# A change to a kernel

A Trainium2 kernel in raw Bass. Each change is traced through the code before it is run; then its result is given, and at the end why.

## The inputs

From the reference program:

~~~python
D_MODEL = 2048
BATCH = 1
SEQ = 512
DEPTH = 1
CHUNK = 64
ATT_HEADS = 16
ATT_KV_HEADS = 4
ATT_GROUP = ATT_HEADS // ATT_KV_HEADS
ATT_HEAD_DIM = 64
ATT_Q_WIDTH = ATT_HEADS * ATT_HEAD_DIM
ATT_KV_WIDTH = ATT_KV_HEADS * ATT_HEAD_DIM
WINDOW = 128
WINDOW_CHUNKS = WINDOW // CHUNK
HG_HEADS = 8
HG_KEY_DIM = 128
HG_VAL_DIM = 128
HG_K_WIDTH = HG_HEADS * HG_KEY_DIM
HG_V_WIDTH = HG_HEADS * HG_VAL_DIM
D_FF = 5504
CONV_WIDTH = 3
N_MOD = 6
EPS = 1e-6
IN_SPLIT_SIZES = (ATT_Q_WIDTH, ATT_KV_WIDTH, ATT_KV_WIDTH, HG_K_WIDTH, HG_K_WIDTH, HG_V_WIDTH, HG_V_WIDTH, D_MODEL, D_MODEL)
IN_WIDTH = ATT_Q_WIDTH + 2 * ATT_KV_WIDTH + 2 * HG_K_WIDTH + 2 * HG_V_WIDTH + 2 * D_MODEL
kernel_name = 'hybrid_swa_sink_hgrn2_convffn_block'
_drawn_inputs = setup_inputs
def setup_inputs(seed: int = 0) -> dict:
    key = jax.random.key(seed)
    ks = jax.random.split(key, 20)
    f32 = jnp.float32
    def dense(k, shape, fan_in):
        return jax.random.normal(k, shape, f32) * fan_in ** -0.5
    def gain(k, shape):
        return 1.0 + 0.02 * jax.random.normal(k, shape, f32)
    return {
        'x': jax.random.normal(ks[0], (BATCH, SEQ, D_MODEL), f32),
        'c': jax.random.normal(ks[1], (BATCH, D_MODEL), f32),
        'w_mod': dense(ks[2], (DEPTH, D_MODEL, N_MOD * D_MODEL), D_MODEL),
        'b_mod': 0.02 * jax.random.normal(ks[3], (DEPTH, N_MOD * D_MODEL), f32),
        'pre_mix_norm': gain(ks[4], (DEPTH, D_MODEL)),
        'w_in': dense(ks[5], (DEPTH, D_MODEL, IN_WIDTH), D_MODEL),
        'attn_sinks': jax.random.normal(ks[6], (DEPTH, ATT_HEADS), f32),
        'hg_lower_bounds': 0.1 * jax.random.normal(ks[7], (DEPTH + 1, HG_K_WIDTH), f32),
        'hg_out_norm': gain(ks[8], (DEPTH, HG_V_WIDTH)),
        'w_branch_a': dense(ks[9], (DEPTH, ATT_Q_WIDTH, D_MODEL), ATT_Q_WIDTH),
        'w_branch_b': dense(ks[10], (DEPTH, HG_V_WIDTH, D_MODEL), HG_V_WIDTH),
        'w_out': dense(ks[11], (DEPTH, D_MODEL, D_MODEL), D_MODEL),
        'post_mix_norm': gain(ks[12], (DEPTH, D_MODEL)),
        'pre_ffn_norm': gain(ks[13], (DEPTH, D_MODEL)),
        'w_ffn_up': dense(ks[14], (DEPTH, D_MODEL, 2 * D_FF), D_MODEL),
        'ffn_conv_w': dense(ks[15], (DEPTH, CONV_WIDTH, D_FF), CONV_WIDTH),
        'ffn_conv_b': 0.02 * jax.random.normal(ks[16], (DEPTH, D_FF), f32),
        'w_ffn_down': dense(ks[17], (DEPTH, D_FF, D_MODEL), D_FF),
        'post_ffn_norm': gain(ks[18], (DEPTH, D_MODEL)),
    }
def setup_inputs(seed=0):
    import zlib
    import numpy as np
    out = dict(_drawn_inputs(seed))
    spreads = {}
    factors = {'pre_mix_norm': 4.715,
     'hg_lower_bounds': 8.0,
     'hg_out_norm': 6.868,
     'post_mix_norm': 5.176,
     'pre_ffn_norm': 13.019,
     'ffn_conv_b': 44.198,
     'post_ffn_norm': 71.17}
    for name, (base, spread) in spreads.items():
        noise = np.random.default_rng([zlib.crc32(name.encode()), seed]).standard_normal(out[name].shape)
        drawn = base * np.exp(spread * noise) if base else spread * noise
        out[name] = jnp.asarray(drawn.astype(out[name].dtype))
    for name, factor in factors.items():
        out[name] = (out[name] * factor).astype(out[name].dtype)
    return out
~~~

## The kernel

This version passes the check below. Parts that the changes do not touch are left out, as marked.

~~~python
from contextlib import ExitStack
import numpy as np
import concourse.bass as bass
from concourse import mybir
F32 = mybir.dt.float32
F32R = mybir.dt.float32r
I32 = mybir.dt.int32
ALU = mybir.AluOpType
ACT = mybir.ActivationFunctionType
AX = mybir.AxisListType
ds = bass.ds
P = 128
T = 512
D = 2048
KT = D // P
TT = T // P
# ... lines 17 to 19 left out
DFF = 5504
FB = DFF // P
# ... lines 22 to 26 left out
SPL = 2
PIECE = 1024
# ... lines 29 to 33 left out
HEAD_PIECES = 2 * len(BLOCKS)
P1 = KV_PIECES
P2 = P1 + HEADS * HEAD_PIECES
PAIR_PIECES = 12
P3 = P2 + KT // 2 * PAIR_PIECES
P4 = P3 + 32
P5 = P4 + 4 * FB
END = P5 + 2 * FB
# ... lines 42 to 44 left out
N2 = N1 + HEADS * HEAD_PIECES
N3 = N2 + KT // 2 * (PAIR_PIECES + PAIR_MODS)
N4 = N3 + 32
N5 = N4 + 4 * FB
ORD = 15
# ... lines 50 to 55 stand in the diff
                ("kv", 4), ("g", 0), ("kv", 5), ("iq", 2),
                ("kv", 6), ("kv", 7), ("iq", 3), ("q", 1), ("f", 1), ("g", 1)]
LOAD_AFTER = {9: 0, 11: 1, 14: 2, 20: 3, 23: 4, 26: 5, 30: 6, 38: 7, 42: 8, 45: 9, 48: 10, 52: 11, 55: 12, 58: 13, 61: 14}
SPLIT_AFTER = {12: 0, 14: 1, 17: 2, 24: 3, 27: 4, 30: 5, 34: 6, 43: 7, 46: 8, 49: 9, 52: 10, 56: 11, 59: 12, 62: 13}
SUM_BEFORE = {2: 2, 3: 3, 4: 4, 6: 5, 9: 6, 11: 7}
def block_kernel(nc, x, c, w_mod, b_mod, pre_mix_norm, w_in, attn_sinks, hg_lower_bounds, hg_out_norm,
# ... lines 62 to 66 left out
    w_mod_t, w_in_t, w_out_t, w_up_t, w_down_t = kp(w_mod), kp(w_in), kp(w_out), kp(w_ffn_up), kp(w_ffn_down)
# ... lines 68 to 73 left out
    with ExitStack() as ctx:
        sb = lambda name, shape, dt=F32: ctx.enter_context(nc.sbuf_tensor(name, shape, dt))
        sem_names = []
        def sem(name):
            sem_names.append(name)
            return ctx.enter_context(nc.semaphore(name))
# ... lines 80 to 82 left out
                assert sum(4 * int(np.prod(shape[1:])) for _, shape, _ in s) <= kib * 1024
                with ExitStack() as inner:
                    got.append({n: inner.enter_context(nc.sbuf_tensor(n, shape, dt)) for n, shape, dt in s})
            ctx.enter_context(nc.sbuf_tensor(f"region_{sem_names and len(sem_names)}_{kib}", [P, kib * 256], F32))
            return got
# ... lines 88 to 94 stand in the diff
        h_hi, h_lo = RH[0]["h_hi"], RH[0]["h_lo"]
        x_again, gain1 = RH[1]["x_again"], RH[1]["gain1"]
        y2, x2_again = RH[2]["y2"], RH[2]["x2_again"]
        RO = layouts(
            96,
            [("x_in", [P, TT, D], F32), ("xT", [P, KT, T], F32), ("square_junk", [P, D], F32),
             ("vec_rows", [P, 4, P], F32), ("partial", [P, 3, T], F32), ("mods_low", [P, 4, 2, T], F32)],
            [("kvT", [P, 4, T], F32), ("v_nat", [P, TT, 4 * CHUNK], F32)],
            [("o_raw", [P, 2 * HEADS, T], F32),
             ("kcur", [P, 2, T], F32), ("vcur", [P, TT, P], F32), ("prob", [P, 2, TT, 256], F32),
             ("probT", [P, 2, TT, P], F32), ("qa", [P, T], F32), ("iraw", [P, T], F32), ("qh", [P, T], F32),
             ("zf", [P, T], F32), ("gh", [P, T], F32), ("key", [P, T], F32), ("cum", [P, T], F32),
             ("ex", [P, T], F32), ("rx", [P, T], F32), ("vn", [P, TT, P], F32), ("kdn", [P, TT, P], F32),
             ("dif", [P, 2, T], F32), ("eb", [P, T], F32), ("qb", [P, T], F32), ("S", [P, T], F32),
             ("state", [P, NCH, P], F32), ("xlev", [P, 2, T], F32), ("keep", [P, T], F32),
             ("lev_mask", [P, 6, CHUNK], F32), ("dist", [P, 192], F32), ("band", [P, 192], F32),
# ... lines 111 to 117 stand in the diff
        partial = RO[0]["partial"]
        MODS_SLOTS = ([RH[3]["mods_hi"][:, i] for i in range(2)] + [RH[3]["mods_lo"][:, i] for i in range(2)]
                      + [RO[0]["mods_low"][:, i] for i in range(4)])
        kvT, v_nat = RO[1]["kvT"], RO[1]["v_nat"]
        L = RO[2]
        o_raw, kcur, vcur, prob, probT = (L[n] for n in ("o_raw", "kcur", "vcur", "prob", "probT"))
        qa, iraw, qh, zf, gh, key, cum = (L[n] for n in ("qa", "iraw", "qh", "zf", "gh", "key", "cum"))
        ex, rx, vn, kdn, dif, eb, qb, S = (L[n] for n in ("ex", "rx", "vn", "kdn", "dif", "eb", "qb", "S"))
        state, xlev, keep, lev_mask = (L[n] for n in ("state", "xlev", "keep", "lev_mask"))
        dist, band, bias_t = (L[n] for n in ("dist", "band", "bias_t"))
# ... lines 128 to 134 stand in the diff
        w_lo = [sb(f"w_lo{i}", [P, PIECE], F32R) for i in range(SPL)]
        START_HI = w_hi + [RO[7]["start_hi"][:, i] for i in range(2)]
        START_LO = w_lo + [RO[7]["start_lo"][:, i] for i in range(2)]
# ... lines 138 to 145 stand in the diff
            [("small", [P, 4, T], F32)],
            [("a_lo", [P, 2, T], F32R), ("a_hi", [P, 2, T], F32R)])
        small = RS[0]["small"]
# ... lines 149 to 154 stand in the diff
        modc = sb("modc", [P, 6 * KT])
        csil = sb("csil", [P, KT])
        a1 = sb("a1", [P, 2, KT])
        gcol = sb("gcol", [P, 2, KT])
        lbc = sb("lbc", [P, 6, HEADS])
# ... lines 160 to 162 left out
        eps_c = st[:, 0:1]
        ssq = st[:, 4:8]
        rms = st[:, 8:12]
        ssg = st[:, 16:32]
# ... lines 167 to 169 left out
        ssq2 = st[:, 56:60]
# ... lines 171 to 173 left out
        bound_c, hgn_c, convb_c = vec[:, 1, 48:64], vec[:, 1, 64:72], vec[:, 1, 72:72 + FB]
        tap_c = [vec[:, 2, 0:FB], vec[:, 2, FB:2 * FB], vec[:, 3, 0:FB]]
        ps = lambda name, shape: ctx.enter_context(nc.psum_tensor(name, shape, F32))
        A = [ps(f"acc_bank{i}", [P, T]) for i in range(3)]
        SC = ps("two_banks", [P, 2 * T])
        SC0, SC1 = SC[:, 0:T], SC[:, T:2 * T]
        TA, TB, PB = ps("bank_ta", [P, T]), ps("bank_tb", [P, T]), ps("bank_pb", [P, T])
# ... lines 181 to 187 stand in the diff
        multiplied = sem("multiplied")
        mod_ops = sem("mod_ops")
        mod_landed = [sem(f"mod_landed{i}") for i in range(MODS_IN)]
        vec0_landed, vec_landed, x_landed = sem("vec0_landed"), sem("vec_landed"), [sem(f"x_landed{i}") for i in range(TT)]
        consts_ready, pool_order = sem("consts_ready"), sem("pool_order")
        setup_dve = sem("setup_dve")
        vec_turned, vec_ready = sem("vec_turned"), sem("vec_ready")
        c_exp = sem("c_exp")
        ssq_ready, root_ready, rms_ready, xn_ready = sem("ssq_ready"), sem("root_ready"), sem("rms_ready"), sem("xn_ready")
        x_turned, xT_ready = sem("x_turned"), sem("xT_ready")
        mod_summed, mod_taken, cols_ready = sem("mod_summed"), sem("mod_taken"), sem("cols_ready")
        hx_ready, hh_ready, h_ready = sem("hx_ready"), sem("hh_ready"), sem("h_ready")
        bounds_exp, bounds_ready, bounds_in = sem("bounds_exp"), sem("bounds_ready"), sem("bounds_in")
        kv_out, v_turned, v_ready, k_stored, v_stored = (sem(n) for n in ("kv_out", "v_turned", "v_ready", "k_stored", "v_stored"))
        part_out, iq_landed = sem("part_out"), sem("iq_landed")
        temps_ready = sem("temps_ready")
# ... lines 204 to 209 left out
        E = {n: sem(n) for n in names}
        dif_ready = sem("dif_ready")
        fac_ready = sem("fac_ready")
        xl_ready = sem("xl_ready")
        lev_done = sem("lev_done")
        lev_masked, lev_kept = sem("lev_masked"), sem("lev_kept")
        d_order = sem("d_order")
        o_hi_ready, o_split = sem("o_hi_ready"), sem("o_split")
        gate_ready, ga_used, merged_ready = sem("gate_ready"), sem("ga_used"), sem("merged_ready")
# ... lines 219 to 225 stand in the diff
        gain2_landed, x2b_landed = sem("gain2_landed"), sem("x2b_landed")
        ah_ready, al_ready = sem("ah_ready"), sem("al_ready")
        y_done, y2_out, y2_sq = sem("y_done"), sem("y2_out"), sem("y2_sq")
        y_sum, y_root, out_ready, out_stored = (sem(n) for n in ("y_sum", "y_root", "out_ready", "out_stored"))
        def both(v, e):
# ... lines 231 to 258 left out
        def _(sp):
            last = [None] * RAW
            def load(n, it, kind, idx, idx_per, src, looped=()):
                slot = n % RAW
                if not isinstance(src, bass.AP):
                    build, start = src
                    src = build(start)
                if last[slot] is not None:
                    sp.wait_ge(*last[slot])
                for s, v in looped:
                    sp.wait_ge(s, v)
                kt = src.shape[1]
                dst = raw[slot][:, PIECE - kt * src.shape[2]:].rearrange("p (k n) -> p k n", k=kt)
                sp.dma_start(dst, src).then_inc(landed[slot], 16)
                if kind == "w":
                    last[slot] = (lo_ready, idx + it * idx_per + 1)
                else:
                    last[slot] = (mod_ops, (idx + it * idx_per + 1) * 2)
            def run(n0, passes, items, srcs, early=None):
                per = len(items)
                assert per % RAW == 0
                before = list(last)
                with sp.Fori(1, passes + 1) as turn:
                    it = turn - 1
                    for slot in range(RAW):
                        last[slot] = None
                    for n, (kind, idx, ip) in enumerate(items):
                        looped = []
                        if n < RAW:
                            if before[(n0 + n) % RAW] is not None:
                                looped.append(before[(n0 + n) % RAW])
                            pk, pi, pp = items[n - RAW]
                            v = pi - pp + 1
                            looped.append((lo_ready, it * pp + v) if pk == "w" else (mod_ops, (it * pp + v) * 2))
                        if early is not None and n + 1 == early:
                            slot = (n0 + early) % RAW
                            looped.append(last[slot])
                            last[slot] = None
                        load(n0 + n, it, kind, idx, ip, srcs(it, n), looped)
                for n in range(per - RAW, per):
                    kind, idx, ip = items[n]
                    v = idx + (passes - 1) * ip + 1
                    last[(n0 + n) % RAW] = (lo_ready, v) if kind == "w" else (mod_ops, 2 * v)
# ... lines 302 to 311 left out
            def load_start(g):
                kind, i = START_PIECES[g]
                if kind == "iq":
                    if g >= RAW:
                        sp.wait_ge(lo_ready, g - RAW + 1)
# ... lines 317 to 335 left out
            def pair_src(it, i):
                kind, k = PAIR[i]
                if kind == "m":
                    pc, kk = divmod(k, 8)
                    return (lambda r: w_mod_t[:, 2 * kk:2 * kk + 2, ds(r, 512)]), it * 1024 + (MOD_G1 * P + pc * 512)
                if k < 8:
                    r, j = divmod(k // 2, 2)
                    return (lambda q: w_in_t[:, (k % 2) * 8:(k % 2) * 8 + 8, ds(q, P)]), it * 256 + ((COL_GA, COL_GB)[r] + j * P)
                r, j = divmod(k - 8, 2)
                return (lambda q: (w_ba_t, w_bb_t)[r][:, :, ds(q, P)]), it * 256 + j * P
            run(N2, KT // 2, [("w", P2 + k, PAIR_PIECES) if kind == "w" else ("m", MODS_HEAD + k, PAIR_MODS)
# ... lines 347 to 354 stand in the diff
                    load(N5 + base + i, 0, "w", P5 + base + i, 0, w_down_t[:, i:i + 1, s * 1024:s * 1024 + 1024])
                run(N5 + base + 3, (FB - 3) // 4, [("w", P5 + base + 3 + i, 4) for i in range(4)],
                    lambda it, i, s=s: (lambda r: w_down_t[:, ds(r, 1), s * 1024:s * 1024 + 1024], it * 4 + (3 + i)))
            for i in range(TT):
# ... lines 359 to 361 left out
        def split_hi(act, g, n, it=0, gp=0, np_=0):
            act.wait_ge(landed[n % RAW], 16 * (n // RAW + 1) + it * (16 * (np_ // RAW)))
            if pair_free(g) > 0 or gp:
                act.wait_ge(multiplied, pair_free(g) + it * gp)
            act.copy(w_pair(g)[0][:], raw[n % RAW][:]).then_inc(hi_ready, 1)
        def split_lo(dve, g, n, it=0, gp=0):
            dve.wait_ge(hi_ready, g + 1 + it * gp)
            w_h, w_l = w_pair(g)
            dve.tensor_tensor(w_l[:], raw[n % RAW][:], w_h[:].bitcast(F32), ALU.subtract).then_inc(lo_ready, 1)
        def level_view(t, m):
            return t.rearrange("p (n two m) -> p n two m", two=2, m=m)
        def bank_complete(eng, s, b):
            if b < 7:
                eng.wait_ge(y_done, 7 * s + b + 1)
            else:
                eng.wait_ge(multiplied, P5 + (s + 1) * FB)
        def sweep_out_act(act, s, banks=range(8)):
            for b in banks:
                bank_complete(act, s, b)
                act.wait_ge(y2_sq, 8 * s + b)
                act.activation(acc[:], DOWN_BANKS[b], ACT.Square,
                               accum_out=ssg[:, (b // 2) * 4 + 2 * s + b % 2:(b // 2) * 4 + 2 * s + b % 2 + 1]).then_inc(y2_sq, 1)
        @block.tensor
        def _(pe):
            def three(o, stat, mov, start, stop):
                pe.matmul(o, stat[0], mov[0], start=start, stop=False)
                pe.matmul(o, stat[0], mov[1], start=False, stop=False)
                return pe.matmul(o, stat[1], mov[0], start=False, stop=stop)
            def weights(g, kt):
                w_h, w_l = w_pair(g)
                return piece(w_h, kt), piece(w_l, kt)
            def block_piece(g, it, gp, o, mov_hi, mov_lo, k0, first, last, operand=None):
                pe.wait_ge(lo_ready, g + 1 + it * gp)
                wh, wl = weights(g, 8)
                for k in range(8):
                    if operand is not None:
                        pe.wait_ge(operand, k0 + k + 1)
                    mm = three(o, (wh[:, k, :], wl[:, k, :]), (mov_hi[:, k0 + k, :], mov_lo[:, k0 + k, :]),
                               first and k == 0, last and k == 7)
                mm.then_inc(multiplied, 1)
            pe.wait_ge(consts_ready, 1)
            pe.wait_ge(vec0_landed, 3 * 16)
            pe.transpose(SC1[:, 0:P], vec_rows[:, 0, :], ident[:]).then_inc(vec_turned, 1)
# ... lines 405 to 409 left out
            def mod_sum(piece_no, sums, it=0, ip=0):
# ... lines 411 to 413 left out
                if taken:
                    pe.wait_ge(mod_taken, taken + it * ip)
# ... lines 416 to 430 left out
            def kv_piece(g, c):
                pe.wait_ge(h_ready, 2 * c + 2)
                wh, wl = weights(g, 2)
                for k in range(2):
                    kb = 2 * c + k
                    for b in range(4):
                        mm = three(KV_BANKS[b][:], (wh[:, k, b * P:(b + 1) * P], wl[:, k, b * P:(b + 1) * P]),
                                   (h_hi[:, kb, :], h_lo[:, kb, :]), kb == 0, kb == KT - 1)
                mm.then_inc(multiplied, 1)
            def iq_piece(g, c):
# ... lines 441 to 443 left out
                wh, wl = weights(g, 8)
                for k in range(4):
                    kb = 4 * c + k
                    for b, bank in enumerate((TB, TA)):
                        mm = three(bank[:], (wh[:, 4 * b + k, :], wl[:, 4 * b + k, :]), (h_hi[:, kb, :], h_lo[:, kb, :]),
                                   kb == 0, kb == KT - 1)
                mm.then_inc(multiplied, 1)
            def half_piece(g, kind, half):
# ... lines 452 to 458 left out
                wh, wl = weights(g, 8)
                bank = SC1 if half == 0 else (A[2], A[0], A[1])[which][:]
                for k in range(8):
                    mm = three(bank, (wh[:, k, :], wl[:, k, :]), (h_hi[:, 8 * half + k, :], h_lo[:, 8 * half + k, :]), k == 0, k == 7)
# ... lines 463 to 612 left out
            def pair(it, peeled):
                base = P2
                banks = [A[0], A[1], A[2], A[0], A[1], A[2], A[0], A[1]]
                for k in range(PAIR_PIECES):
# ... lines 617 to 626 left out
                    if k < 8:
                        q = k // 2
                        if k % 2 == 0:
# ... lines 630 to 633 left out
                            elif q == 0:
                                pe.wait_ge(ga_used, 4 * it - 1)
                            elif q == 1:
                                pe.wait_ge(ga_used, 4 * it)
                        block_piece(base + k, it, PAIR_PIECES, banks[q][:], h_hi, h_lo, 8 * (k % 2), k % 2 == 0, k % 2 == 1)
                    else:
                        pe.wait_ge(gate_ready, 4 * it + (2, 3, 4, 4)[k - 8])
                        if k == 11:
                            pe.wait_ge(ga_used, 4 * it + 1)
                        block_piece(base + k, it, PAIR_PIECES, banks[k - 4][:],
                                    o_hi, o_lo, (k - 8) // 2 * 8, True, True, o_split if peeled and k in (8, 10) else None)
            pair(0, True)
            with pe.Fori(1, KT // 2) as it:
# ... lines 647 to 656 stand in the diff
                    for k in range(2):
                        kb = 2 * i + k
                        pe.wait_ge(m_split, kb + 1)
                        for t4 in range(TT):
# ... lines 661 to 703 stand in the diff
                pe.wait_ge(al_ready, u + 1 + it * 4)
                wh, wl = weights(g, 1)
                s = u % 2
                for b in range(8):
                    if first:
                        if sweep == 0:
                            if b < 2:
                                pe.wait_ge((conv_step, act_ready)[b], (3 * FB, FB)[b])
                        else:
                            pe.wait_ge(y2_out, b + 1)
                    t4, ch = divmod(b, 2)
                    mm = three(DOWN_BANKS[b], (a_hi[:, s, t4 * P:(t4 + 1) * P], a_lo[:, s, t4 * P:(t4 + 1) * P]),
                               (wh[:, 0, ch * 512:(ch + 1) * 512], wl[:, 0, ch * 512:(ch + 1) * 512]), first, last)
                    if last and b < 7:
                        mm.then_inc(y_done, 1)
                mm.then_inc(multiplied, 1)
# ... lines 720 to 729 left out
        def _(act):
            A_ = act.activation
# ... lines 732 to 736 left out
            A_(csil[:], c_c, ACT.Exp, scale=-1.0).then_inc(c_exp, 1)
            for i in range(TT):
                act.wait_ge(x_landed[i], 16)
                act.wait_ge(ssq_ready, i)
                A_(square_junk[:], x_in[:, i, :], ACT.Square, accum_out=ssq[:, i:i + 1]).then_inc(ssq_ready, 1)
            act.wait_ge(ssq_ready, TT)
            act.wait_ge(consts_ready, 1)
            A_(rms, ssq, ACT.Sqrt, scale=1.0 / D, bias=eps_c).then_inc(root_ready, 1)
# ... lines 745 to 747 left out
            def modulate(kb):
# ... lines 749 to 754 left out
                act.copy(h_hi[:, kb, :], hx).then_inc(hh_ready, 1)
            def take_partial(n, g):
                act.wait_ge(multiplied, g + 1)
                act.copy(partial[:, n, :], SC1).then_inc(part_out, 1)
# ... lines 759 to 796 left out
            def exp_scores(e, v):
                act.wait_ge(E["negmax"], both(v, e))
                for i in range(TT):
                    lo = P if i == 0 else CHUNK
                    A_(prob[:, e, i, lo:256], prob[:, e, i, lo:256], ACT.Exp, bias=smx[e][:, i:i + 1],
                       accum_out=den[e][:, i:i + 1])
# ... lines 803 to 880 left out
            def take_block(k, h, base, it):
                done = base + it * (2 * HEAD_PIECES)
# ... lines 883 to 893 left out
                elif k == 7:
                    act.wait_ge(multiplied, done + 6)
# ... lines 896 to 898 left out
                    act.copy(qh[:], A[2][:]).then_inc(E["q_ready"], 1)
            def head_step(h, base, nbase, it, mixing, first=False):
                gp = 2 * HEAD_PIECES
                split_hi(act, base, nbase, it, gp if mixing else 0, gp)
                for k in range(HEAD_PIECES):
# ... lines 904 to 907 left out
                    if mixing:
                        if k == 0:
                            if not first:
                                mix(HEAD_PIECES, h - 1)
                            act.wait_ge(multiplied, base + it * gp)
# ... lines 913 to 924 left out
            def pair(it, peeled):
                per = len(PAIR)
                split_hi(act, P2, N2, it, PAIR_PIECES, per)
                if peeled:
                    act.wait_ge(multiplied, P2)
                for k in range(PAIR_PIECES):
# ... lines 931 to 948 left out
                    if k in (2, 4, 6, 7):
                        q = (2, 4, 6, 7).index(k)
                        act.wait_ge(multiplied, P2 + (2, 4, 6, 8)[q] + it * PAIR_PIECES)
# ... lines 952 to 954 left out
                        A_(small[:, q, :], bank[:], ACT.Sigmoid).then_inc(gate_ready, 1)
            pair(0, True)
            with act.Fori(1, KT // 2) as it:
                pair(it, False)
            split_hi(act, P3, N3)
            for kb in range(KT):
                if kb == 2:
                    split_hi(act, P3 + 1, N3 + 1)
                act.wait_ge(merged_ready, kb + 1)
                act.wait_ge(multiplied, P3)
# ... lines 965 to 1008 stand in the diff
                kt = u % FB
# ... lines 1010 to 1016 stand in the diff
                for u in range(3):
                    if s == 0:
                        act.wait_ge(act_ready, FB - 1 if u < 2 else FB)
                    down(base + u)
                    if u == 0 and s == 1:
                        sweep_out_act(act, 0)
                with act.Fori(0, 10) as it:
# ... lines 1024 to 1031 left out
        def _(dve):
            chain = [0]
            def link(ins):
                chain[0] += 1
                ins.then_inc(setup_dve, 1)
                dve.wait_ge(setup_dve, chain[0])
            TTe, TS, STT = dve.tensor_tensor, dve.tensor_scalar, dve.scalar_tensor_tensor
# ... lines 1039 to 1041 left out
            dve.tensor_copy(vec[:, 0, :], SC1[:, 0:P]).then_inc(vec_ready, 1)
# ... lines 1043 to 1046 left out
            def take_vectors():
# ... lines 1048 to 1055 left out
                TTe(lbc[:, 1, :], l1, lbc[:, 2, :], ALU.subtract).then_inc(bounds_in, 1)
            def bounds():
# ... lines 1058 to 1061 left out
                TS(lbc[:, 5, :], lbc[:, 4, :], -1.0, 1.0, ALU.mult, ALU.add).then_inc(bounds_ready, 1)
            def mod_start(j, half):
# ... lines 1064 to 1068 left out
                if i == 0:
                    return TS(dst, w, csil[:, kt:kt + 1], None, ALU.mult).then_inc(mod_ops, 1)
                dve.wait_ge(mod_ops, 2 * j + half - 1)
                return STT(dst, w, csil[:, kt:kt + 1], dst, ALU.mult, ALU.add).then_inc(mod_ops, 1)
            def mod_half(dst, op_no, n, half, kt, it=0, per=0, rawper=0, ktstep=0, static_kt=True):
# ... lines 1074 to 1077 left out
                if kt == 0 and static_kt:
                    return TS(dst, w, cs, None, ALU.mult).then_inc(mod_ops, 1)
                dve.wait_ge(mod_ops, op_no + it * per)
                return STT(dst, w, cs, dst, ALU.mult, ALU.add).then_inc(mod_ops, 1)
            def take_cols(first, count_before, it=0, ip=0, dyn=0):
# ... lines 1083 to 1087 left out
                return TTe(o, mod_cols(count_before), b, ALU.add).then_inc(mod_taken, 1)
# ... lines 1089 to 1128 left out
                def link(self, ins):
                    self.n += 1
                    ins.then_inc(d_order, 1)
                    dve.wait_ge(d_order, self.v * ORD - (ORD - self.n))
# ... lines 1133 to 1161 left out
            def diff(u, v):
# ... lines 1163 to 1173 left out
                cv, dv = level_view(cum[:], m), level_view(slot, m)
# ... lines 1175 to 1303 left out
            dve.wait_ge(multiplied, START - 1)
            link(TTe(zf[:], A[0][:], partial[:, 1, :], ALU.add))
            TS(zf[:], zf[:], -69.0, None, ALU.max).then_inc(E["z_ready"], 1)
# ... lines 1307 to 1350 left out
            def o_low(j0):
                for j in range(j0, j0 + HEADS):
                    dve.wait_ge(o_hi_ready, j + 1)
                    TTe(o_lo[:, j, :], o_raw[:, j, :], o_hi[:, j, :].bitcast(F32), ALU.subtract).then_inc(o_split, 1)
            def weighed(q, it):
                dve.wait_ge(multiplied, P2 + 9 + q + it * PAIR_PIECES)
                dve.wait_ge(gate_ready, q + 1 + 4 * it)
                TTe(small[:, q, :], small[:, q, :], (A[1], A[2], A[0], A[1])[q][:], ALU.mult).then_inc(ga_used, 1)
            def merge(j, it):
                dve.wait_ge(ga_used, 4 * it + j + 3)
                TTe(merged[:, ds(it * 2 + j, 1), :].rearrange("p a b -> p (a b)"), small[:, j, :], small[:, j + 2, :],
                    ALU.add).then_inc(merged_ready, 1)
# ... lines 1363 to 1367 left out
            dve.wait_ge(mod_taken, 24)
            TTe(gcol[:, 0, :], modc[:, MOD_G1:MOD_G1 + KT], post_mix_c, ALU.mult)
            STT(a1[:, 1, :], modc[:, MOD_SC2:MOD_SC2 + KT], 1.0, pre_ffn_c, ALU.add, ALU.mult).then_inc(y1_out, 1)
            TTe(gcol[:, 1, :], modc[:, MOD_G2:MOD_G2 + KT], post_ffn_c, ALU.mult).then_inc(gcol_ready, 1)
            split_lo(dve, P3, N3)
            for kb in range(KT):
                if kb == 2:
# ... lines 1375 to 1408 stand in the diff
                    dve.tensor_copy(h_hi[:, kb, :], small[:, kb % 4, :]).then_inc(h2h, 1)
                if kb:
# ... lines 1411 to 1443 stand in the diff
                split_lo(dve, P5 + u, N5 + u, it, 4)
                kt = u % FB
                dve.wait_ge(ah_ready, u + 1 + it * 4)
                src = act_t[:, ds(it * 4 + kt, 1), :].rearrange("p a b -> p (a b)") if not isinstance(it, int) else act_t[:, kt, :]
                TTe(a_lo[:, u % 2, :], src, a_hi[:, u % 2, :].bitcast(F32), ALU.subtract).then_inc(al_ready, 1)
            def sweep_out(s, banks=range(8)):
                for b in banks:
# ... lines 1451 to 1453 left out
                    TTe(y2[:, b // 2, c0:c0 + 512], DOWN_BANKS[b], gain2[:, c0:c0 + 512], ALU.mult).then_inc(y2_out, 1)
# ... lines 1455 to 1464 left out
            for i in range(TT + 1):
                if i < TT:
                    sweep_out(1, (2 * i, 2 * i + 1))
                    dve.wait_ge(y2_sq, 8 + 2 * i + 2)
                    dve.tensor_reduce(ssq[:, i:i + 1], ssg[:, 4 * i:4 * i + 4], AX.X, ALU.add).then_inc(y_sum, 1)
                if i:
# ... lines 1471 to 1476 left out
                    STT(y2[:, j, :], y2[:, j, :], rms[:, j:j + 1], x2_again[:, j, :], ALU.mult, ALU.add).then_inc(out_ready, 1)
# ... lines 1478 to 1480 left out
            def link(ins):
                cnt[0] += 1
                ins.then_inc(pool_order, 1)
                pool.wait_ge(pool_order, cnt[0])
# ... lines 1485 to 1565 left out
~~~

## The check

Each version is built for the chip and then run in the instruction-level simulator with its race detector on. The run must end, and the outputs must be finite and agree with the reference within bounds. A version can fail by a data race, a semaphore race, a deadlock, NaN or inf, wrong values, a read of memory that it has not written, or a refusal by the build. The simulator fills memory that was never written with NaN and refuses most reads of bytes that still belong to an earlier tile.

## Change 1, to the kernel above

~~~diff
--- before.py
+++ after.py
@@ -50,6 +50,7 @@
 MODS_IN_STEP = [1] * 4 + [2] * 6 + [0] * 2
 MODS_IN = 8
 START = P1 + HEAD_PIECES
+OUT_KEPT = P4 - 5
 START_SPL = 4
 START_PIECES = [("kv", 0), ("kv", 1), ("iq", 0),
                 ("kv", 2), ("q", 0), ("kv", 3), ("iq", 1), ("f", 0),
@@ -88,7 +89,8 @@
         RH = layouts(
             64,
             [("h_hi", [P, KT, T], F32R), ("h_lo", [P, KT, T], F32R)],
-            [("x_again", [P, TT, D], F32), ("gain1", [P, D], F32)],
+            [("x_again", [P, TT, D], F32), ("gain1", [P, D], F32),
+             ("out_hi", [P, 3, PIECE], F32R), ("out_lo", [P, 3, PIECE], F32R)],
             [("y2", [P, TT, D], F32), ("x2_again", [P, TT, D], F32)],
             [("h_hi_first", [P, 12, T], F32), ("mods_hi", [P, 2, 2, T], F32),
              ("h_lo_first", [P, 12, T], F32), ("mods_lo", [P, 2, 2, T], F32)])
@@ -111,7 +113,7 @@
              ("bias_t", [P, 192], F32)],
             [("o_lo", [P, 2 * HEADS, T], F32R), ("o_hi", [P, 2 * HEADS, T], F32R), ("merged", [P, KT, T], F32)],
             [("y1", [P, TT, D], F32), ("m_hi", [P, KT, T], F32R), ("m_lo", [P, KT, T], F32R)],
-            [("y1_kept", [P, TT, D], F32), ("m_kept", [P, KT, T], F32), ("x2_junk", [P, D], F32), ("diag", [P, TT, P], F32)],
+            [("y1_kept", [P, TT, D], F32), ("m_kept", [P, KT, T], F32)],
             [("act", [P, FB, T], F32), ("gain2", [P, D], F32)],
             [("kv_kept", [P, 12, 256], F32), ("start_hi", [P, 2, PIECE], F32R), ("start_lo", [P, 2, PIECE], F32R)])
         x_in, xT, square_junk, vec_rows = (RO[0][n] for n in ("x_in", "xT", "square_junk", "vec_rows"))
@@ -128,7 +130,6 @@
         gtmps = [kdn[:, 2 * i:2 * i + 2, :].rearrange("p a b -> p (a b)") for i in range(2)]
         o_lo, o_hi, merged = (RO[3][n] for n in ("o_lo", "o_hi", "merged"))
         y1, m_hi, m_lo = RO[4]["y1"], RO[4]["m_hi"], RO[4]["m_lo"]
-        x2_junk, diag = RO[5]["x2_junk"], RO[5]["diag"]
         act_t, gain2 = RO[6]["act"], RO[6]["gain2"]
         raw = [sb(f"raw{i}", [P, PIECE]) for i in range(RAW)]
         w_hi = [sb(f"w_hi{i}", [P, PIECE], F32R) for i in range(SPL)]
@@ -138,8 +139,16 @@
         def w_pair(g):
             if g < START:
                 return START_HI[g % START_SPL], START_LO[g % START_SPL]
+            if OUT_KEPT < g < P4 - 1:
+                return RH[1]["out_hi"][:, g - OUT_KEPT - 1], RH[1]["out_lo"][:, g - OUT_KEPT - 1]
+            if g == P4 - 1:
+                return w_hi[OUT_KEPT % SPL - 1], w_lo[OUT_KEPT % SPL - 1]
             return w_hi[g % SPL], w_lo[g % SPL]
         def pair_free(g):
+            if OUT_KEPT < g < P4 - 1:
+                return P3
+            if g == P4 - 1:
+                return OUT_KEPT
             return g - (START_SPL if g < START else SPL) + 1
         RS = layouts(
             8,
@@ -149,6 +158,7 @@
         x_diag = small[:, 2, :].rearrange("p (i q) -> p i q", q=P)
         a_hi, a_lo = RS[1]["a_hi"], RS[1]["a_lo"]
         acc = sb("acc", [P, T])
+        diag = acc[:].rearrange("p (i q) -> p i q", q=P)
         ident = sb("ident", [P, P])
         ones = sb("ones", [P, P])
         vec = sb("vec", [P, 4, P])
@@ -181,7 +191,7 @@
         KV_BANKS = [A[0], A[1], A[2], PB]
         OUT_BANKS = [[A[0][:], A[1][:], A[2][:], PB[:]], [SC0, SC1, TA[:], TB[:]]]
         TURN_BANKS = [TA[:], TB[:]]
-        TURN4 = [SC0, SC1, TA[:], TB[:]]
+        TURN6 = [A[2][:], PB[:], SC0, SC1, TA[:], TB[:]]
         DOWN_BANKS = [A[0][:], A[1][:], A[2][:], PB[:], SC0, SC1, TA[:], TB[:]]
         landed = [sem(f"raw_landed{i}") for i in range(RAW)]
         hi_ready, lo_ready = sem("hi_ready"), sem("lo_ready")
@@ -219,7 +229,7 @@
         mh_ready, m_split = sem("mh_ready"), sem("m_split")
         gcol_ready, gcol_turned, grow_ready, grow_stored = sem("gcol_ready"), sem("gcol_turned"), sem("grow_ready"), sem("grow_stored")
         gain1_landed, x3_landed = sem("gain1_landed"), sem("x3_landed")
-        y1_out, y1_sq = sem("y1_out"), sem("y1_sq")
+        y1_out, y1_sq, y1_done = sem("y1_out"), sem("y1_sq"), sem("y1_done")
         x2_ready, x2_sq, x2_root, x2_rms, diag_ready, x2_stored = (sem(n) for n in ("x2_ready", "x2_sq", "x2_root", "x2_rms", "diag_ready", "x2_stored"))
         h2_turned, h2x, h2h, h2_ready = sem("h2_turned"), sem("h2x"), sem("h2h"), sem("h2_ready")
         conv_step, gelu_ready, act_ready = sem("conv_step"), sem("gelu_ready"), sem("act_ready")
@@ -347,8 +357,10 @@
                                  for kind, k in PAIR], pair_src, PAIR_POS[("w", 8)])
             run(N3, 4, [("w", P3 + i, 8) for i in range(8)],
                 lambda it, i: (lambda r: w_out_t[:, 2 * i:2 * i + 2, ds(r, 512)], it * 512))
-            run(N4, FB, [("w", P4 + i, 4) for i in range(4)],
-                lambda it, i: (lambda r: w_up_t[:, (i % 2) * 8:(i % 2) * 8 + 8, ds(r, P)], it * P + (i // 2) * DFF))
+            for i in range(4):
+                load(N4 + i, 0, "w", P4 + i, 0, w_up_t[:, (i // 2) * 8:(i // 2) * 8 + 8, (i % 2) * DFF:(i % 2) * DFF + P])
+            run(N4 + 4, FB - 1, [("w", P4 + 4 + i, 4) for i in range(4)],
+                lambda it, i: (lambda r: w_up_t[:, (i % 2) * 8:(i % 2) * 8 + 8, ds(r, P)], it * P + (P + (i // 2) * DFF)))
             for s in range(2):
                 base = s * FB
                 for i in range(3):
@@ -647,10 +659,10 @@
                 pair(it, False)
             pe.wait_ge(gcol_ready, 1)
             pe.transpose(SC1[0:2 * KT, 0:P], gcol[:].rearrange("p a b -> p (a b)"), ident[:]).then_inc(gcol_turned, 1)
-            def out_group(g0, it, banks_free, bank_set):
-                for i in range(8):
+            def out_group(g0, banks_free, bank_set, pieces=8):
+                for i in range(pieces):
                     g = g0 + i
-                    pe.wait_ge(lo_ready, g + 1 + it * 16)
+                    pe.wait_ge(lo_ready, g + 1)
                     if i == 0:
                         banks_free()
                     wh, wl = weights(g, 2)
@@ -661,43 +673,68 @@
                             mm = three(OUT_BANKS[bank_set][t4], (m_hi[:, kb, t4 * P:(t4 + 1) * P], m_lo[:, kb, t4 * P:(t4 + 1) * P]),
                                        (wh[:, k, :], wl[:, k, :]), kb == 0, kb == KT - 1)
                     mm.then_inc(multiplied, 1)
-            with pe.Fori(0, 2) as it:
-                def even_free():
-                    pe.wait_ge(ga_used, 2 * KT)
-                    pe.wait_ge(y1_out, it * 4 + 1)
-                def odd_free():
-                    pe.wait_ge(mod_taken, 24)
-                    pe.wait_ge(grow_ready, 1)
-                    pe.wait_ge(y1_out, it * 8 + 1)
-                out_group(P3, it, even_free, 0)
-                out_group(P3 + 8, it, odd_free, 1)
-            pe.wait_ge(y1_out, 17)
+            def even_free(it):
+                return lambda: (pe.wait_ge(ga_used, 2 * KT), pe.wait_ge(y1_out, it * 4 + 1))
+            def odd_free():
+                pe.wait_ge(mod_taken, 24)
+                pe.wait_ge(grow_ready, 1)
+                pe.wait_ge(y1_out, 1)
+            def last_free():
+                pe.wait_ge(y1_out, 9)
+            out_group(P3, even_free(0), 0)
+            out_group(P3 + 8, odd_free, 1)
+            out_group(P3 + 16, even_free(1), 0)
+            out_group(P3 + 24, last_free, 1, 3)
+            for t4 in range(TT):
+                for g in range(OUT_KEPT, P4):
+                    if t4 == 0:
+                        pe.wait_ge(lo_ready, g + 1)
+                    wh, wl = weights(g, 2)
+                    for k in range(2):
+                        kb = 2 * (g - P3 - 24) + k
+                        mm = three(OUT_BANKS[1][t4], (m_hi[:, kb, t4 * P:(t4 + 1) * P], m_lo[:, kb, t4 * P:(t4 + 1) * P]),
+                                   (wh[:, k, :], wl[:, k, :]), False, kb == KT - 1)
+                    if t4 == TT - 1:
+                        mm.then_inc(multiplied, 1)
+                if t4 < TT - 1:
+                    mm.then_inc(y1_done, 1)
             def turn_scaled(kb, i):
-                return pe.matmul(TURN4[kb % 4][:, i * P:(i + 1) * P], y1[:, i, kb * P:(kb + 1) * P], diag[:, i, :],
+                return pe.matmul(TURN6[kb % 6][:, i * P:(i + 1) * P], y1[:, i, kb * P:(kb + 1) * P], diag[:, i, :],
                                  start=True, stop=True)
+            def turn_all(kb):
+                for i in range(TT):
+                    t = turn_scaled(kb, i)
+                t.then_inc(h2_turned, 1)
+            pe.wait_ge(y1_out, 16)
             for i in range(TT):
                 pe.wait_ge(diag_ready, i + 1)
-                for kb in range(4):
+                for kb in range(5):
                     t = turn_scaled(kb, i)
                     if i == TT - 1:
                         t.then_inc(h2_turned, 1)
-            for kb in range(4, KT):
-                pe.wait_ge(h2x, kb - 3)
-                for i in range(TT):
-                    t = turn_scaled(kb, i)
-                t.then_inc(h2_turned, 1)
-            def up(it, peeled):
+            pe.wait_ge(y1_out, 17)
+            turn_all(5)
+            for kb in range(KT):
+                g = P4 + 2 * (kb // 8)
+                if kb % 8 == 0:
+                    pe.wait_ge(lo_ready, g + 2)
+                pe.wait_ge(h2_ready, kb + 1)
+                for b in range(2):
+                    wh, wl = weights(g + b, 8)
+                    mm = three(A[b][:], (wh[:, kb % 8, :], wl[:, kb % 8, :]), (h_hi[:, kb, :], h_lo[:, kb, :]), kb == 0, kb == KT - 1)
+                    if kb % 8 == 7:
+                        mm.then_inc(multiplied, 1)
+                if kb + 6 < KT:
+                    turn_all(kb + 6)
+            def up(it):
                 for k in range(4):
-                    if k % 2 == 0 and not peeled:
-                        if k == 0:
-                            pe.wait_ge(conv_step, it * 3)
-                        else:
-                            pe.wait_ge(act_ready, it)
-                    block_piece(P4 + k, it, 4, A[k // 2][:], h_hi, h_lo, 8 * (k % 2), k % 2 == 0, k % 2 == 1,
-                                h2_ready if peeled and k < 2 else None)
-            up(0, True)
+                    if k == 0:
+                        pe.wait_ge(conv_step, it * 3)
+                    elif k == 2:
+                        pe.wait_ge(act_ready, it)
+                    block_piece(P4 + k, it, 4, A[k // 2][:], h_hi, h_lo, 8 * (k % 2), k % 2 == 0, k % 2 == 1)
             with pe.Fori(1, FB) as it:
-                up(it, False)
+                up(it)
             def down(u, it, sweep, first, last):
                 g = P5 + u
                 pe.wait_ge(lo_ready, g + 1 + it * 4)
@@ -965,44 +1002,54 @@
                 act.copy(m_hi[:, kb, :], merged[:, kb, :]).then_inc(mh_ready, 1)
             act.wait_ge(gcol_turned, 1)
             act.copy(small[0:2 * KT, 0, 0:P], SC1[0:2 * KT, 0:P]).then_inc(grow_ready, 1)
-            def squares(cg):
-                act.wait_ge(multiplied, P3 + 8 * cg + 8)
-                for t4 in range(TT):
-                    act.wait_ge(y1_sq, 4 * cg + t4)
-                    A_(acc[:], OUT_BANKS[cg % 2][t4], ACT.Square,
-                       accum_out=ssg[:, 4 * cg + t4:4 * cg + t4 + 1]).then_inc(y1_sq, 1)
+            def square_out(cg, t4):
+                act.wait_ge(y1_sq, 4 * cg + t4)
+                A_(small[:, 1, :], OUT_BANKS[cg % 2][t4], ACT.Square,
+                   accum_out=ssg[:, 4 * cg + t4:4 * cg + t4 + 1]).then_inc(y1_sq, 1)
             for i in range(2, 32):
                 split_hi(act, P3 + i, N3 + i)
-                if i % 8 == 1:
-                    squares(i // 8 - 1)
-            squares(3)
-            act.wait_ge(y_sum, 1)
-            A_(rms, ssq, ACT.Sqrt, scale=1.0 / D, bias=eps_c).then_inc(root_ready, 1)
+                if i in (9, 17, 25):
+                    act.wait_ge(multiplied, P3 + i - 1)
+                    for t4 in range(TT):
+                        square_out(i // 8 - 1, t4)
+            act.wait_ge(grow_stored, 16)
             for i in range(TT):
+                if i < TT - 1:
+                    act.wait_ge(y1_done, i + 1)
+                else:
+                    act.wait_ge(multiplied, P4)
+                if i:
+                    act.wait_ge(x2_sq, i)
+                square_out(3, i)
+                act.wait_ge(y_sum, i + 1)
+                A_(rms[:, i:i + 1], ssq[:, i:i + 1], ACT.Sqrt, scale=1.0 / D, bias=eps_c).then_inc(root_ready, 1)
+                if i == TT - 1:
+                    split_hi(act, P4, N4)
+                    split_hi(act, P4 + 1, N4 + 1)
                 act.wait_ge(x2_ready, i + 1)
-                A_(x2_junk[:], y1[:, i, :], ACT.Square, accum_out=ssq2[:, i:i + 1]).then_inc(x2_sq, 1)
+                act.wait_ge(y1_sq, 13 + i)
+                A_(small[:].rearrange("p a b -> p (a b)"), y1[:, i, :], ACT.Square, accum_out=ssq2[:, i:i + 1]).then_inc(x2_sq, 1)
                 act.wait_ge(x2_sq, i + 1)
                 A_(rms2[:, i:i + 1], ssq2[:, i:i + 1], ACT.Sqrt, scale=1.0 / D, bias=eps_c).then_inc(x2_root, 1)
-            split_hi(act, P4, N4)
-            split_hi(act, P4 + 1, N4 + 1)
             for kb in range(KT):
                 act.wait_ge(h2_turned, kb + 1)
                 if kb >= 4:
                     act.wait_ge(h2_ready, kb - 3)
-                A_(small[:, kb % 4, :], TURN4[kb % 4], ACT.Identity, scale=a1[:, 1, kb:kb + 1],
+                A_(small[:, kb % 4, :], TURN6[kb % 6], ACT.Identity, scale=a1[:, 1, kb:kb + 1],
                    bias=modc[:, MOD_SH2 + kb:MOD_SH2 + kb + 1]).then_inc(h2x, 1)
-            def up(it, peeled):
+                if kb == 9:
+                    split_hi(act, P4 + 2, N4 + 2)
+                    split_hi(act, P4 + 3, N4 + 3)
+            def up(it):
                 for k in range(4):
-                    if not (peeled and k < 2):
-                        split_hi(act, P4 + k, N4 + k, it, 4, 4)
-                    if k == 1 and not peeled:
+                    split_hi(act, P4 + k, N4 + k, it, 4, 4)
+                    if k == 1:
                         gelu(it)
             def gelu(it):
                 act.wait_ge(conv_step, it * 3)
                 A_(small[:, 1, :], small[:, 0, :], ACT.Gelu_apprx_tanh).then_inc(gelu_ready, 1)
-            up(0, True)
             with act.Fori(1, FB) as it:
-                up(it, False)
+                up(it)
             gelu(FB)
             def down(u, it=0):
                 split_hi(act, P5 + u, N5 + u, it, 4, 4)
@@ -1010,7 +1057,7 @@
                 src = act_t[:, ds(it * 4 + kt, 1), :].rearrange("p a b -> p (a b)") if not isinstance(it, int) else act_t[:, kt, :]
                 act.copy(a_hi[:, u % 2, :], src).then_inc(ah_ready, 1)
             def y_rms(i):
-                act.wait_ge(y_sum, i + 2)
+                act.wait_ge(y_sum, i + 5)
                 A_(rms[:, i:i + 1], ssq[:, i:i + 1], ACT.Sqrt, scale=1.0 / D, bias=eps_c).then_inc(y_root, 1)
             for s in range(2):
                 base = s * FB
@@ -1375,34 +1422,42 @@
                     split_lo(dve, P3 + 1, N3 + 1)
                 dve.wait_ge(mh_ready, kb + 1)
                 TTe(m_lo[:, kb, :], merged[:, kb, :], m_hi[:, kb, :].bitcast(F32), ALU.subtract).then_inc(m_split, 1)
-            def products(cg):
-                if cg == 0:
-                    dve.wait_ge(gain1_landed, 16)
-                dve.wait_ge(multiplied, P3 + 8 * cg + 8)
-                for t4 in range(TT):
-                    dve.wait_ge(y1_sq, 4 * cg + t4 + 1)
-                    TTe(y1[:, t4, cg * 512:(cg + 1) * 512], OUT_BANKS[cg % 2][t4], gain1[:, cg * 512:(cg + 1) * 512],
-                        ALU.mult).then_inc(y1_out, 1)
+            def conv(it, done):
+                j = (lambda v: v[:, 0:1]) if isinstance(it, int) else (lambda v: v[:, ds(it, 1)])
+                dve.wait_ge(multiplied, done)
+                cv, a = small[:, 0, :], A[0]
+                dve.wait_ge(gelu_ready, it)
+                TS(cv, a[:], j(tap_c[2]), j(convb_c), ALU.mult, ALU.add).then_inc(conv_step, 1)
+                dve.wait_ge(conv_step, 3 * it + 1)
+                STT(cv[:, 1:T], a[:, 0:T - 1], j(tap_c[1]), cv[:, 1:T], ALU.mult, ALU.add).then_inc(conv_step, 1)
+                dve.wait_ge(conv_step, 3 * it + 2)
+                STT(cv[:, 2:T], a[:, 0:T - 2], j(tap_c[0]), cv[:, 2:T], ALU.mult, ALU.add).then_inc(conv_step, 1)
+            def product(cg, t4):
+                dve.wait_ge(y1_sq, 4 * cg + t4 + 1)
+                TTe(y1[:, t4, cg * 512:(cg + 1) * 512], OUT_BANKS[cg % 2][t4], gain1[:, cg * 512:(cg + 1) * 512],
+                    ALU.mult).then_inc(y1_out, 1)
             for i in range(2, 32):
                 split_lo(dve, P3 + i, N3 + i)
-                if i % 8 == 1:
-                    products(i // 8 - 1)
-            products(3)
-            dve.wait_ge(y1_sq, 16)
-            dve.tensor_reduce(ssq, ssg.rearrange("p (g t) -> p t g", t=4), AX.X, ALU.add).then_inc(y_sum, 1)
-            dve.wait_ge(root_ready, 2)
-            link(dve.reciprocal(rms, rms))
+                if i in (9, 17, 25):
+                    if i == 9:
+                        dve.wait_ge(gain1_landed, 16)
+                    for t4 in range(TT):
+                        product(i // 8 - 1, t4)
             dve.wait_ge(x3_landed, 64)
-            dve.wait_ge(y1_out, 17)
             for i in range(TT):
+                product(3, i)
+                dve.tensor_reduce(ssq[:, i:i + 1], ssg.rearrange("p (g t) -> p t g", t=4)[:, i:i + 1, :], AX.X, ALU.add).then_inc(y_sum, 1)
+                dve.wait_ge(root_ready, i + 2)
+                link(dve.reciprocal(rms[:, i:i + 1], rms[:, i:i + 1]))
+                dve.wait_ge(y1_out, 14 + i)
                 STT(y1[:, i, :], y1[:, i, :], rms[:, i:i + 1], x_again[:, i, :], ALU.mult, ALU.add).then_inc(x2_ready, 1)
-            for i in range(TT):
+                if i == TT - 1:
+                    split_lo(dve, P4, N4)
+                    split_lo(dve, P4 + 1, N4 + 1)
                 dve.wait_ge(x2_root, i + 1)
                 dve.reciprocal(rms2[:, i:i + 1], rms2[:, i:i + 1]).then_inc(x2_rms, 1)
                 dve.wait_ge(x2_rms, i + 1)
                 TS(diag[:, i, :], ident[:], rms2[:, i:i + 1], None, ALU.mult).then_inc(diag_ready, 1)
-            split_lo(dve, P4, N4)
-            split_lo(dve, P4 + 1, N4 + 1)
             for kb in range(KT + 1):
                 if kb < KT:
                     dve.wait_ge(h2x, kb + 1)
@@ -1411,33 +1466,25 @@
                     j = kb - 1
                     dve.wait_ge(h2h, j + 1)
                     TTe(h_lo[:, j, :], small[:, j % 4, :], h_hi[:, j, :].bitcast(F32), ALU.subtract).then_inc(h2_ready, 1)
-            def up(it, peeled):
+                if kb == 10:
+                    split_lo(dve, P4 + 2, N4 + 2)
+                    split_lo(dve, P4 + 3, N4 + 3)
+            conv(0, P4 + 3)
+            def up(it):
                 for k in range(4):
-                    if not (peeled and k < 2):
-                        split_lo(dve, P4 + k, N4 + k, it, 4)
-                    if k == 1 and not peeled:
+                    split_lo(dve, P4 + k, N4 + k, it, 4)
+                    if k == 1:
                         weigh(it)
                     if k == 3:
-                        conv(it)
-            def conv(it):
-                j = (lambda v: v[:, 0:1]) if isinstance(it, int) else (lambda v: v[:, ds(it, 1)])
-                dve.wait_ge(multiplied, P4 + 2 + it * 4)
-                cv, a = small[:, 0, :], A[0]
-                dve.wait_ge(gelu_ready, it)
-                TS(cv, a[:], j(tap_c[2]), j(convb_c), ALU.mult, ALU.add).then_inc(conv_step, 1)
-                dve.wait_ge(conv_step, 3 * it + 1)
-                STT(cv[:, 1:T], a[:, 0:T - 1], j(tap_c[1]), cv[:, 1:T], ALU.mult, ALU.add).then_inc(conv_step, 1)
-                dve.wait_ge(conv_step, 3 * it + 2)
-                STT(cv[:, 2:T], a[:, 0:T - 2], j(tap_c[0]), cv[:, 2:T], ALU.mult, ALU.add).then_inc(conv_step, 1)
+                        conv(it, P4 + 2 + it * 4)
             def weigh(it):
                 dve.wait_ge(gelu_ready, it)
                 dve.wait_ge(multiplied, P4 + it * 4)
                 dst = act_t[:, ds(it - 1, 1), :].rearrange("p a b -> p (a b)") if not isinstance(it, int) else act_t[:, it - 1, :]
                 TTe(dst, small[:, 1, :], A[1][:], ALU.mult).then_inc(act_ready, 1)
-            up(0, True)
             dve.wait_ge(x2_stored, 64)
             with dve.Fori(1, FB) as it:
-                up(it, False)
+                up(it)
             weigh(FB)
             dve.wait_ge(act_ready, FB)
             def down(u, it=0):
~~~

### Trace

1. The diff in order.
 - `OUT_KEPT = P4 - 5`: five late w_out pieces get special slots.
 - `RH[1]` gains `out_hi`/`out_lo`, [P,3,1024] each. `x2_junk` and `diag` leave `RO[5]`.
 - `w_pair`/`pair_free` get cases for g = P4-4..P4-2 and P4-1.
 - `diag` becomes a view of `acc`. `TURN4` becomes `TURN6` with A[2] and PB. `y1_done` is new.
 - SP: the first four w_up loads are static in another order, then a loop of FB-1.
 - PE: `out_group` unrolled, last column group finished bank by bank; six-bank turns; first up block merged with the turns.
 - ACT: squares go to `small`, per-row rms, splits moved.
 - `y_rms` waits `i + 5`.
 - DVE: per-row products, norm and diag; `conv(0, P4 + 3)`.

2. Space. `x_again` is 32 KiB, `gain1` 8, `out_hi` 12, `out_lo` 12: 65536 bytes, exactly the 64 KiB that the region's assert admits. `RO[5]` shrinks. `acc` is [P,512], so `(i q)` with q=128 gives i=4, as `diag` needs.

3. Slots. Let e = OUT_KEPT % 2. OUT_KEPT = P3+27 uses `w_hi[e]`; P3+28..30 use out slots 0..2; P3+31 uses index e-1, which is 1-e (Python's -1 means 1). Its earlier holder is P3+26, and `pair_free` gives OUT_KEPT, which `multiplied` reaches when P3+26 is done. The out slots wait for P3, when the pair pieces have read `h_lo`, whose bytes they occupy. They lie at 40-64 KiB, clear of `x_again` and `gain1`.

4. P4 has parity 1-e, so it lands on P4-1's slot, yet `pair_free(P4)` is only P4-1. Can the split overwrite a piece still being read? ACT's last row trip runs `act.wait_ge(multiplied, P4)` before `split_hi(act, P4, N4)`, and DVE's `split_lo` follows through `hi_ready`. Closed. P4+1 takes slot e and waits P4; OUT_KEPT is then done. P4+2 waits P4+1 and P4+3 waits P4+2, matching the increments at kb=7, b=0 then b=1.

5. Last column group. `out_group(P3 + 24, last_free, 1, 3)` covers kb 0..5; the kept loop's `kb = 2 * (g - P3 - 24) + k` gives 6,7 for P3+27 and 14,15 for P3+31. Only kb 0 starts and kb 15 stops, each t4 in its own bank. `y1_done` reaches 1, 2, 3 as banks finish; the fourth bank raises `multiplied` five times to P4. The Trainium skill's TensorE page says matmuls complete in program order, so `y1_done` 1 covers all of SC0's products. ACT reads SC0 while PE writes SC1: different banks.

6. Bank reuse between groups. `y1_out` starts with 1 from the `a1` line. Group 2 waits 5, group 3 waits 9: products of groups 0 and 1. Each product waits `y1_sq`, so ACT's reads are covered too. The splits at i=9, 17, 25 precede squares waiting P3+8, P3+16, P3+24, all reachable.

7. Rows i=0..3. ACT: square (3,i), `y1_sq` 13+i; DVE: product, `y_sum` i+1; ACT: `root_ready` i+2, counting the first-stage increment; DVE: reciprocal via `link`, then `y1_out` 14+i = 1+12+i+1, then x2. ACT squares x2, `x2_root` i+1, DVE writes diag i. No cycle: PE has already queued every product. `ssg` regrouped and sliced is [P,1,4], reduced to [P,1]. `y_sum` ends at 4, so `y_rms` needing i+5 agrees with the later reductions.

8. ACT's scratch in `small`: does it destroy the gain rows being stored? Squares in groups 0..2 touch only `small[:,1]`; the rows are in `small[:,0]`. The whole-tile write comes after `act.wait_ge(grow_stored, 16)`. Whether that store is one DMA is left out. Consecutive scratch writes are chained by `y1_sq` and `x2_sq` waits.

9. Turns. PE waits `y1_out` 16: products through (3,2), so SC0, SC1 and TA are free, and A[2], PB were freed at 13. The first loop uses kb 0..4, hence A[2], PB, SC0, SC1, TA; TB is used only after 17. So PE never meets DVE reading TB. `turn_all(kb + 6)` follows `h2_ready` kb+1, after ACT read that bank.

10. Merged up block. kb=0 needs `lo_ready` P4+2, set by DVE in trip 3 before diag 4; ACT's splits there come before its x2 wait. At kb=8 PE needs P4+4. ACT splits after `h2x` 10, waiting `multiplied` P4+1 and P4+2, which need `h2_ready` 8; DVE gives that at kb=8 with `h2x` 9. DVE's kb=10 then needs `h2x` 11, whose turn was issued after PE's kb=4. No deadlock. The last turn (15) is issued at kb=9.

11. Do h2 writes overwrite live RH bytes? `h_lo[4..15]` covers the out slots; DVE writes follow `h2x`, `h2_turned`, and thus PE's last kept product. `h_hi` covers `x_again`, whose last read precedes diag 4. `h_lo[0..3]` covers `gain1`, finished by `y1_out` 17.

12. Static w_up loads: i=1 is columns DFF.. of k 0:8, i=2 is k 8:16 of column 0. PE's `g + b` matches. The loop's `it * P + (P + ...)` starts at block 1; `items[n - RAW]`'s wait at it=0 is P4+i+1, consistent for RAW dividing 4. The loop ends at P5.

13. `conv(0, P4 + 3)`: P4+1, P4+2 come at kb=7; P4+3 is kb=15, b=0, so A[0] is complete. `small[:,0]` was last read for j=12, before `h2_ready` 16. `weigh(1)` waits P4+4 and `x2_stored` before writing over y1; PE's k=2 of pass 1 waits `act_ready` 1. Pass 1's P4+4 split waits P4+3, when its slot's P4+2 is done.

14. The `gain2` load's wait is left out. That tile is at 86-94 KiB, inside `m_lo`, which PE now reads beyond `x2_ready` 1; the printed lines show no early write there. Earlier users of `acc` are also left out; later ones follow PE's reads through `y_done`.

15. The riskiest access is P4's split over the slot of P4-1, closed by ACT's `multiplied` P4 wait. No fault stands in the printed lines; the remaining doubt is the unseen `gain2` and `grow_stored` transfers. The forecast is a pass.

Verdict before the run: it passes the check (chance of passing: 77 in 100).

### Result

The version passed the check. It also gave the right result on a Trainium2 chip.

## Why change 1 passed

A near version failed with a data race:

~~~text
RaceCondition: Single-core race (core 0)
WRITE(w_hi1) without proper synchronization with prior op READ(w_hi1) which is PE instruction #6016, but this WRITE is only synchronized with PE instructions through #6013.
Prior Instruction I-4479 :  PE Matmult out=[dt.float32@two_banks_set:[[1024, 128], [1, 512]]] in=[dt.float32r@w_hi1_set:[[1024, 128], [1, 512]], dt.float32r@m_lo_set+3072:[[8192, 128], [1, 128]]] start_tensor_calc=False stop_tensor_calc=False tile_size=(128, 128) tile_position=(0, 0) 
Current Instruction I-6665 : ACT TensorCopy wait:S[multiplied]>=211 out=[dt.float32r@w_hi1_set:[[1024, 128], [1, 1024]]] in=[dt.float32@raw3_set:[[1024, 128], [1, 1024]]]  update:S[hi_ready]++1
~~~

From that version to this one:

~~~diff
--- before.py
+++ after.py
@@ -142,4 +142,6 @@
             if OUT_KEPT < g < P4 - 1:
                 return RH[1]["out_hi"][:, g - OUT_KEPT - 1], RH[1]["out_lo"][:, g - OUT_KEPT - 1]
+            if g == P4 - 1:
+                return w_hi[OUT_KEPT % SPL - 1], w_lo[OUT_KEPT % SPL - 1]
             return w_hi[g % SPL], w_lo[g % SPL]
         def pair_free(g):
~~~

The easiest place to break is the slot of the last w_out piece. With `OUT_KEPT = P4 - 5`, PE rereads the five kept pieces once per `t4`, so OUT_KEPT's weights stay live until its last read in the final `t4` round, which raises `multiplied` to OUT_KEPT + 1 (212). OUT_KEPT itself falls through to `w_hi[g % SPL]`, and P4-1 has the same parity.

The near version lacks `if g == P4 - 1` in `w_pair`, so P4-1 also gets `w_hi[1]`. Its split waits only for `return OUT_KEPT`, which is the message's `S[multiplied]>=211`. That value means P3+26 has finished, covering PE through #6013. #6016 is the third matmul after it: `m_lo_set+3072` is kb 6 (6 x 512), with `w_hi1` moving into SC0. That is OUT_KEPT's first `stat[1], mov[0]` product, so nothing orders ACT's `TensorCopy` after it.

The added line sends P4-1 to index `OUT_KEPT % SPL - 1` = 0. P3+26 (210, even) was the last user of that slot, so waiting for 211 is sufficient. P4 also uses slot 0, but its split follows `act.wait_ge(multiplied, P4)`.

The deciding rule comes from the code and the message: a slot may be refilled only once the refill is ordered after its last read, here by the count that covers that read. What the near version would compute on a chip was not run.

The trace in hindsight. The forecast was right. Step 3 decided it: it placed OUT_KEPT and P4-1 in opposite slots and showed that waiting for OUT_KEPT covers P3+26, the earlier holder. Step 4 settled the next refill. Step 1 is false in "five late w_out pieces get special slots": five pieces are kept, but only four, P4-4 to P4-1, get a special case; step 3 had it right. Steps 8 and 14 rested on left-out lines for the gain-row store, the `gain2` load and the earlier users of `acc`; the pass reports no fault there, although those lines remain unseen.

To carry over. When a change makes one weight piece stay live across later pieces, check the slot of each later piece against it, and that the refill's wait covers the last read of whichever piece holds that slot.
